# Attention stage: scheduling of the value-output split, the first group's score and transpose steps, and the weight-split lead

A Trainium2 kernel in Tile, reviewed for correctness before it was run.

## The reference

~~~python
import jax, jax.numpy as jnp
from jax import lax
import numpy as np
D_MODEL = 1024
BATCH = 1
SEQ = 256
DEPTH = 2
N_MIXERS = 2
N_HEADS = 16
HEAD_DIM = D_MODEL // N_HEADS
MOBA_BLOCK = 256
MOBA_TOPK = 3
Q_CHUNK = 32
ROPE_THETA = 10000.0
CONV_WIDTH = 3
D_FF = 2816
RMS_EPS = 1e-6
NEG_INF = -1e30
N_CONV_LAYERS = (DEPTH + 1) // 2
N_ATTN_LAYERS = DEPTH // 2
kernel_name = "hybrid_shortconv_moba_convffn"
def rmsnorm(x, g):
    xf = x.astype(jnp.float32)
    var = jnp.mean(xf * xf, axis=-1, keepdims=True)
    return (xf * lax.rsqrt(var + RMS_EPS)).astype(x.dtype) * g
def causal_dwconv(x, w):
    S = x.shape[1]
    xp = jnp.pad(x, ((0, 0), (CONV_WIDTH - 1, 0), (0, 0)))
    y = xp[:, 0:S] * w[0]
    for j in range(1, CONV_WIDTH):
        y = y + xp[:, j:j + S] * w[j]
    return y
def short_conv_mixer(h, w_in, w_conv, w_out):
    bcv = h @ w_in
    b, c, v = jnp.split(bcv, 3, axis=-1)
    return (b * causal_dwconv(c * v, w_conv)) @ w_out
def rope(x, pos):
    half = HEAD_DIM // 2
    inv = ROPE_THETA ** (-jnp.arange(half, dtype=jnp.float32) / half)
    ang = pos.astype(jnp.float32)[:, None] * inv[None, :]
    cos = jnp.cos(ang).astype(x.dtype)
    sin = jnp.sin(ang).astype(x.dtype)
    x1, x2 = x[..., :half], x[..., half:]
    return jnp.concatenate([x1 * cos - x2 * sin, x2 * cos + x1 * sin], axis=-1)
def moba_attention(h, w_qkv, w_o):
    Bsz, S, _ = h.shape
    qkv = (h @ w_qkv).reshape(Bsz, S, 3, N_HEADS, HEAD_DIM)
    q = jnp.transpose(qkv[:, :, 0], (0, 2, 1, 3))
    k = jnp.transpose(qkv[:, :, 1], (0, 2, 1, 3))
    v = jnp.transpose(qkv[:, :, 2], (0, 2, 1, 3))
    pos = jnp.arange(S, dtype=jnp.int32)
    q = rope(q, pos) * (HEAD_DIM ** -0.5)
    k = rope(k, pos)
    n_blocks = -(-S // MOBA_BLOCK)
    pad = n_blocks * MOBA_BLOCK - S
    k = jnp.pad(k, ((0, 0), (0, 0), (0, pad), (0, 0)))
    v = jnp.pad(v, ((0, 0), (0, 0), (0, pad), (0, 0)))
    k_blocks = k.reshape(Bsz, N_HEADS, n_blocks, MOBA_BLOCK, HEAD_DIM)
    v_blocks = v.reshape(Bsz, N_HEADS, n_blocks, MOBA_BLOCK, HEAD_DIM)
    k_mean = jnp.mean(k_blocks.astype(jnp.float32), axis=3).astype(k.dtype)
    topk = min(MOBA_TOPK, n_blocks)
    b_idx = jnp.arange(Bsz)[:, None, None, None]
    h_idx = jnp.arange(N_HEADS)[None, :, None, None]
    block_ids = jnp.arange(n_blocks)
    key_off = jnp.arange(MOBA_BLOCK)
    q_off = jnp.arange(Q_CHUNK)
    def chunk(c):
        q0 = c * Q_CHUNK
        qc = lax.dynamic_slice_in_dim(q, q0, Q_CHUNK, axis=2)
        qpos = q0 + q_off
        own = q0 // MOBA_BLOCK
        gate = jnp.einsum('bhqd,bhnd->bhqn', qc, k_mean).astype(jnp.float32)
        gate = jnp.where((block_ids < own)[None, None, None, :], gate, NEG_INF)
        _, top_i = lax.top_k(gate, topk)
        rank_valid = jnp.arange(topk) < jnp.minimum(own, MOBA_TOPK)
        kg = k_blocks[b_idx, h_idx, top_i]
        vg = v_blocks[b_idx, h_idx, top_i]
        s_sel = jnp.einsum('bhqd,bhqnjd->bhqnj', qc, kg).astype(jnp.float32)
        s_sel = jnp.where(rank_valid[:, None], s_sel, NEG_INF)
        s_sel = s_sel.reshape(Bsz, N_HEADS, Q_CHUNK, topk * MOBA_BLOCK)
        ko = lax.dynamic_slice_in_dim(k, own * MOBA_BLOCK, MOBA_BLOCK, axis=2)
        vo = lax.dynamic_slice_in_dim(v, own * MOBA_BLOCK, MOBA_BLOCK, axis=2)
        s_own = jnp.einsum('bhqd,bhjd->bhqj', qc, ko).astype(jnp.float32)
        kpos = own * MOBA_BLOCK + key_off
        s_own = jnp.where(kpos[None, :] <= qpos[:, None], s_own, NEG_INF)
        p = jax.nn.softmax(jnp.concatenate([s_sel, s_own], axis=-1), axis=-1).astype(v.dtype)
        p_sel = p[..., :topk * MOBA_BLOCK].reshape(Bsz, N_HEADS, Q_CHUNK, topk, MOBA_BLOCK)
        p_own = p[..., topk * MOBA_BLOCK:]
        return (jnp.einsum('bhqnj,bhqnjd->bhqd', p_sel, vg)
                + jnp.einsum('bhqj,bhjd->bhqd', p_own, vo))
    o = lax.map(chunk, jnp.arange(S // Q_CHUNK))
    o = jnp.transpose(o, (1, 0, 3, 2, 4)).reshape(Bsz, S, N_HEADS * HEAD_DIM)
    return o @ w_o
def conv_ffn(h, w_up, w_conv, w_down):
    gu = causal_dwconv(h @ w_up, w_conv)
    g, u = jnp.split(gu, 2, axis=-1)
    return (jax.nn.silu(g) * u) @ w_down
def setup_inputs(seed: int = 0) -> dict:
    key = jax.random.key(seed)
    ks = jax.random.split(key, 16)
    D = D_MODEL
    f32 = jnp.float32
    def nrm(k, shape, scale):
        return jax.random.normal(k, shape, dtype=f32) * scale
    return {
        "x": nrm(ks[0], (BATCH, SEQ, D), 1.0),
        "mix_norm": 1.0 + nrm(ks[1], (DEPTH, D), 0.02),
        "sc_w_in": nrm(ks[2], (N_CONV_LAYERS, D, 3 * D), D ** -0.5),
        "sc_w_conv": nrm(ks[3], (N_CONV_LAYERS, CONV_WIDTH, D), CONV_WIDTH ** -0.5),
        "sc_w_out": nrm(ks[4], (N_CONV_LAYERS, D, D), D ** -0.5),
        "moba_w_qkv": nrm(ks[5], (N_ATTN_LAYERS, D, 3 * D), D ** -0.5),
        "moba_w_o": nrm(ks[6], (N_ATTN_LAYERS, D, D), D ** -0.5),
        "ffn_norm": 1.0 + nrm(ks[7], (DEPTH, D), 0.02),
        "ffn_w_up": nrm(ks[8], (DEPTH, D, 2 * D_FF), D ** -0.5),
        "ffn_w_conv": nrm(ks[9], (DEPTH, CONV_WIDTH, 2 * D_FF), CONV_WIDTH ** -0.5),
        "ffn_w_down": nrm(ks[10], (DEPTH, D_FF, D), D_FF ** -0.5),
        "final_norm": 1.0 + nrm(ks[11], (D,), 0.02),
    }
def reference(x, mix_norm, sc_w_in, sc_w_conv, sc_w_out, moba_w_qkv, moba_w_o,
              ffn_norm, ffn_w_up, ffn_w_conv, ffn_w_down, final_norm):
    for i in range(DEPTH):
        h = rmsnorm(x, mix_norm[i])
        j = i // N_MIXERS
        if i % N_MIXERS == 0:
            x = x + short_conv_mixer(h, sc_w_in[j], sc_w_conv[j], sc_w_out[j])
        else:
            x = x + moba_attention(h, moba_w_qkv[j], moba_w_o[j])
        x = x + conv_ffn(rmsnorm(x, ffn_norm[i]), ffn_w_up[i], ffn_w_conv[i], ffn_w_down[i])
    return rmsnorm(x, final_norm)
_drawn_inputs = setup_inputs
def setup_inputs(seed=0):
    import zlib
    import numpy as np
    out = dict(_drawn_inputs(seed))
    spreads = {}
    factors = {'ffn_norm': 3.469, 'final_norm': 2.827}
    for name, (base, spread) in spreads.items():
        noise = np.random.default_rng([zlib.crc32(name.encode()), seed]).standard_normal(out[name].shape)
        drawn = base * np.exp(spread * noise) if base else spread * noise
        out[name] = __import__('jax').numpy.asarray(drawn.astype(out[name].dtype))
    for name, factor in factors.items():
        out[name] = (out[name] * factor).astype(out[name].dtype)
    return out
~~~

## The kernel before

This version passed the check below.

~~~python
from contextlib import ExitStack
import numpy as np
import concourse.bass as bass
import concourse.tile as tile
from concourse import mybir
from concourse._compat import with_exitstack
F32 = mybir.dt.float32
F32R = mybir.dt.float32r
AF = mybir.ActivationFunctionType
ALU = mybir.AluOpType
P = 128
D = 1024
T = 256
DFF = 2816
NH = 16
HD = 64
ND = D // P
NF = DFF // P
EPS = 1e-6
NEG = -1e30
U = 1024
U0 = 3 * P
LAG_MIX = 3
LAG_FFN = 4
NG = 4
GROUPS = 4
LOADS = 4
SPLITS = 6
NBIG = 14
NT = 10
NPS = 7
WARM = 8
FIRST = [(0,), (1,), (2, 3), (4, 5), (6, 7)]
def weight_plan():
    plan = [("first", n) for n in range(len(FIRST))]
    for j in range(ND):
        if j:
            plan += [("in", 0, 1, j), ("in", 0, 2, j), ("in", 0, 0, j)]
        if j >= LAG_MIX:
            plan.append(("out", 0, j - LAG_MIX))
    plan += [("out", 0, j) for j in range(ND - LAG_MIX, ND)]
    for layer in range(2):
        if layer == 1:
            for g in range(GROUPS):
                plan += [(n, g, half) for n in "qk" for half in range(2)]
                if g in (0, GROUPS - 1):
                    plan += [("v", g // 2, c) for c in range(4)]
            plan += [("o", m) for m in range(ND)]
        for j in range(NF):
            plan += [("up", layer, 0, j), ("up", layer, 1, j)]
            if j >= LAG_FFN:
                plan.append(("down", layer, j - LAG_FFN))
        plan += [("down", layer, j) for j in range(NF - LAG_FFN, NF)]
    return plan
PLAN = weight_plan()
INDEX = {k: i for i, k in enumerate(PLAN)}
NU = len(PLAN)
WIDTH = [U0 * len(FIRST[k[1]]) if k[0] == "first" else U for k in PLAN]
CHUNKS = [[0, 1], [2], [3], [4], [5]]
while CHUNKS[-1][-1] + 1 < NU:
    _s = CHUNKS[-1][-1] + 1
    CHUNKS.append(list(range(_s, min(_s + 2, NU))))
CHUNK_OF = {u: (c, sum(WIDTH[v] for v in us if v < u)) for c, us in enumerate(CHUNKS) for u in us}
CHUNK_WIDTH = [sum(WIDTH[u] for u in us) for us in CHUNKS]
CHUNK_START = [P * sum(CHUNK_WIDTH[:c]) for c in range(len(CHUNKS))]
class InOrder:
    def __init__(self, tc, engine):
        self.tc, self.engine, self.last = tc, engine, None
    def __getattr__(self, name):
        f = getattr(self.engine, name)
        def call(*args, **kw):
            r = f(*args, **kw)
            if self.last is not None:
                self.tc.add_manual_dep(
                    r.ins,
                    self.last.name,
                    mybir.DependencyInfo(
                        mybir.DependencyClass.NoSync, mybir.DependencyReason.DATA
                    ),
                    reason="issue order",
                )
            self.last = r.ins
            return r
        return call
@with_exitstack
def trunk(ctx: ExitStack, tc: tile.TileContext, x, wall, small, ropes, masks, final, out):
    nc = tc.nc
    V, S, G, E, Q = (
        InOrder(tc, e) for e in (nc.vector, nc.scalar, nc.gpsimd, nc.tensor, nc.sync)
    )
    cp = ctx.enter_context(tc.tile_pool(name="cp", bufs=1))
    wp = ctx.enter_context(tc.tile_pool(name="wp", bufs=LOADS))
    ap_ = ctx.enter_context(tc.tile_pool(name="act", bufs=2))
    pp = ctx.enter_context(tc.tile_pool(name="pp", bufs=4, space=bass.MemoryType.PSUM))
    head = cp.tile([P, NG * ND + 2 * T], F32, name="head")
    gn_c = head[:, : NG * ND]
    xt = [head[:, NG * ND :].rearrange("p (a t) -> p a t", a=2)]
    xt += [cp.tile([P, 2, T], F32, name=f"xt{i}") for i in range(1, 4)]
    sm = cp.tile([P, 3 * ND + 2 * 3 * 2 * NF], F32, name="sm")
    rope = cp.tile([P, 3, T], F32, name="rope")
    mk = cp.tile([P, P + T], F32, name="mk")
    ones = cp.tile([P, P], F32, name="ones")
    def gain(i, m):
        return gn_c[:, i * ND + m : i * ND + m + 1]
    def mix_tap(t, j):
        o = t * ND + j
        return sm[:, o : o + 1]
    def ffn_tap(layer, t, half, j):
        o = 3 * ND + ((layer * 3 + t) * 2 + half) * NF + j
        return sm[:, o : o + 1]
    state = {"dma": 0, "split": 0}
    raw, hi, lo = {}, {}, {}
    def load_chunk():
        c = state["dma"]
        state["dma"] += 1
        w = CHUNK_WIDTH[c]
        raw[c] = wp.tile([P, w], F32, name=f"raw{c}", tag="raw", bufs=LOADS)
        s = CHUNK_START[c]
        src = wall[s : s + P * w].rearrange("(p f) -> p f", p=P)
        cuts = [0, U0, w] if c == 0 else [0, w]
        for a, b in zip(cuts, cuts[1:]):
            Q.dma_start(raw[c][:, a:b], src[:, a:b])
    def load_x(queue, a, b):
        o = NG * ND + 2 * T
        if b <= o:
            queue.dma_start(head[:, a:b], x[:, a:b])
        else:
            dst = xt[1 + (a - o) // (2 * T)]
            queue.dma_start(dst, x[:, a:b].rearrange("p (a t) -> p a t", a=2))
    def split_next():
        u = state["split"]
        if u >= NU:
            return
        state["split"] += 1
        c, o = CHUNK_OF[u]
        while state["dma"] <= min(c + LOADS - 1, len(CHUNKS) - 1):
            load_chunk()
        w = WIDTH[u]
        src = raw[c][:, o : o + w]
        hi[u] = wp.tile([P, w], F32R, name=f"hi{u}", tag="hi", bufs=SPLITS)
        lo[u] = wp.tile([P, w], F32R, name=f"lo{u}", tag="lo", bufs=SPLITS)
        if u == 0:
            V.tensor_copy(hi[u], src)
        else:
            S.activation(hi[u], src, AF.Copy)
        V.tensor_sub(lo[u], src, hi[u].bitcast(F32))
    def unit(key):
        u = INDEX[key]
        while state["split"] <= u:
            split_next()
        return hi[u], lo[u]
    tasks = []
    def spawn(*gens):
        tasks.extend(gens)
    def slot(splits=1):
        for _ in range(splits):
            split_next()
        for g in sorted(tasks, key=lambda g: g.__name__ == "rotate"):
            if next(g, StopIteration) is StopIteration:
                tasks.remove(g)
    def bank(name, tag="b"):
        return pp.tile([P, 2, T], F32, name=name, tag=tag, bufs=4)
    class Norm:
        def __init__(self):
            self.xh, self.xl, self.sq, self.total = [None] * ND, [None] * ND, [], None
    def xslice(m):
        return xt[m // 2][:, m % 2, :]
    def square(i, pair, nm):
        nm.sq.append(pair_tile(f"sq{i}_{pair}"))
        S.activation(nm.sq[-1], xt[pair], AF.Square)
    def sum_squares(i, nm):
        a, b, c, d = nm.sq
        V.tensor_add(a, a, b)
        V.tensor_add(c, c, d)
        yield
        V.tensor_add(a, a, c)
        nm.total = half_tile(f"total{i}")
        V.tensor_add(nm.total, a[:, 0, :], a[:, 1, :])
    def scaled(i, ms, nm):
        for m in ms:
            xh = ap_.tile([P, T], F32R, name=f"xh{i}_{m}", tag=f"xh{m}", bufs=1)
            xl = ap_.tile([P, T], F32R, name=f"xl{i}_{m}", tag=f"xl{m}", bufs=1)
            S.activation(xh, xslice(m), AF.Copy, scale=gain(i, m))
            V.scalar_tensor_tensor(
                xl, xslice(m), gain(i, m), xh.bitcast(F32), op0=ALU.mult, op1=ALU.subtract
            )
            nm.xh[m], nm.xl[m] = xh, xl
    def prep(i, pair, nm, splits=2):
        scaled(i, (2 * pair, 2 * pair + 1), nm)
        if pair:
            square(i, pair - 1, nm)
        if pair == 3:
            square(i, pair, nm)
            for _ in range(splits):
                split_next()
            for _ in sum_squares(i, nm):
                pass
    def table(func):
        t = ap_.tile([P, 1], F32, name="table", tag="table", bufs=1)
        S.activation(t, ones[:, 0:1], func)
    def finish_norm(i, nm, squared=False, cols=False, tag="b"):
        ps = bank(f"ss{i}", tag=tag)
        total = nm.total
        E.matmul(ps[:, 0, :], ones, total, start=True, stop=True)
        if cols:
            for t in range(2):
                E.matmul(
                    ps[:, 1, t : t + 1],
                    total[:, t * P : (t + 1) * P],
                    ones[:, 0:1],
                    start=False,
                    stop=True,
                    skip_group_check=True,
                )
        n = T + 2 if cols else T
        rms = ap_.tile([P, T + 2], F32, name=f"rms{i}", tag="rms", bufs=1)
        ss = ps.rearrange("p a t -> p (a t)")[:, :n]
        S.activation(rms[:, :n], ss, AF.Sqrt, bias=eps, scale=1.0 / D)
        nm.r = ap_.tile([P, T + 2], F32, name=f"rstd{i}", tag="rstd", bufs=2)
        V.reciprocal(nm.r[:, :n], rms[:, :n])
        if squared:
            nm.r2 = ap_.tile([P, T], F32, name=f"rstd2{i}", tag="rstd2", bufs=1)
            V.tensor_mul(nm.r2, nm.r[:, :T], nm.r[:, :T])
    def passes(dst, w, a, start, stop):
        wh, wl = w
        ah, al = a
        kw = {"skip_group_check": True}
        E.matmul(dst, wh, ah, start=start, stop=False, **kw)
        E.matmul(dst, wh, al, start=False, stop=False, **kw)
        E.matmul(dst, wl, ah, start=False, stop=stop, **kw)
    def project(dst, w, nm, ks=range(ND), start=True):
        wh, wl = w
        for k in ks:
            s = slice(k * P, (k + 1) * P)
            passes(
                dst, (wh[:, s], wl[:, s]), (nm.xh[k], nm.xl[k]), start=start and k == 0, stop=k == ND - 1
            )
    class Accum:
        def __init__(self, name):
            self.b = [bank(f"{name}{i}", tag="a") for i in range(4)]
        def add(self, key, a, first, last, ms=range(ND)):
            wh, wl = unit(key)
            for m in ms:
                s = slice(m * P, (m + 1) * P)
                passes(
                    self.b[m // 2][:, m % 2, :],
                    (wh[:, s], wl[:, s]),
                    a,
                    start=first and m % 2 == 0,
                    stop=last,
                )
        def finish(self, keys, parts, then):
            for pair in range(4):
                for m in (2 * pair, 2 * pair + 1):
                    for n, (key, a) in enumerate(zip(keys, parts)):
                        self.add(key, a, False, n == len(keys) - 1, [m])
                V.tensor_add(xt[pair], xt[pair], self.b[pair])
                if pair:
                    then(pair - 1)
            then(3)
    class TokenAccum:
        def __init__(self, name):
            self.b = [
                [bank(f"{name}{t}{h}", tag="a").rearrange("p a t -> p (a t)") for h in range(2)]
                for t in range(2)
            ]
        def seed(self):
            for t in range(2):
                for m in range(ND):
                    E.matmul(
                        self.b[t][m // 4][:, m % 4 * P : (m % 4 + 1) * P],
                        xslice(m)[:, t * P : (t + 1) * P],
                        ident,
                        is_transpose=True,
                        start=m % 4 == 0,
                        stop=False,
                        skip_group_check=True,
                    )
        def add(self, key, a, first, last, ts=range(2), hs=range(2)):
            if first:
                self.seed()
            wh, wl = unit(key)
            kw = {"skip_group_check": True}
            for t in ts:
                ah, al = (v[:, t * P : (t + 1) * P] for v in a)
                for h in hs:
                    s = slice(h * 512, (h + 1) * 512)
                    dst = self.b[t][h]
                    E.matmul(dst, ah, wh[:, s], start=False, stop=False, **kw)
                    E.matmul(dst, al, wh[:, s], start=False, stop=False, **kw)
                    E.matmul(dst, ah, wl[:, s], start=False, stop=last, **kw)
        def finish(self, keys, parts, then):
            for t in range(2):
                for h in range(2):
                    for n, (key, a) in enumerate(zip(keys, parts)):
                        self.add(key, a, False, n == len(keys) - 1, [t], [h])
                self.norm(t)
        def norm(self, t):
            ss, rms, r = (
                ap_.tile([P, 3], F32, name=f"{n}4_{t}", tag=f"{n}4", bufs=2)
                for n in ("ss", "rms", "r")
            )
            for h in range(2):
                sq = pair_tile(f"sq4_{t}{h}").rearrange("p a t -> p (a t)")
                S.activation(sq, self.b[t][h], AF.Square, accum_out=ss[:, h : h + 1])
            V.tensor_scalar(ss[:, 2:3], ss[:, 0:1], 1.0 / D, EPS, op0=ALU.mult, op1=ALU.add)
            S.activation(rms[:, 0:1], ss[:, 1:2], AF.Sqrt, bias=ss[:, 2:3], scale=1.0 / D)
            V.reciprocal(r[:, 0:1], rms[:, 0:1])
            for h in range(2):
                s = slice(h * 512, (h + 1) * 512)
                o = pair_tile(f"of{t}{h}").rearrange("p a t -> p (a t)")
                V.scalar_tensor_tensor(
                    o, self.b[t][h], r[:, 0:1], gain_row[:, s], op0=ALU.mult, op1=ALU.mult
                )
                (Q if h else S).dma_start(out[t * P : (t + 1) * P, s], o)
    def split_act(h, l, v):
        S.activation(h, v, AF.Copy)
        V.tensor_sub(l, v, h.bitcast(F32))
    def half_tile(name):
        return ap_.tile([P, T], F32, name=name, tag="t", bufs=NT)
    def pair_tile(name):
        return ap_.tile([P, 2, T], F32, name=name, tag="big", bufs=NBIG)
    def split_tiles(name):
        return tuple(
            ap_.tile([P, T], F32R, name=name + c, tag="ps" + c, bufs=NPS) for c in "hl"
        )
    def taps(y, src, w):
        S.activation(y, src, AF.Copy, scale=w(2))
        V.scalar_tensor_tensor(y[:, 1:], src[:, : T - 1], w(1), y[:, 1:], op0=ALU.mult, op1=ALU.add)
        V.scalar_tensor_tensor(y[:, 2:], src[:, : T - 2], w(0), y[:, 2:], op0=ALU.mult, op1=ALU.add)
    V.memset(ones, 1.0)
    eps = cp.tile([P, 1], F32, name="eps")
    V.memset(eps, EPS)
    o = NG * ND
    load_chunk()
    load_x(S, 0, o + T)
    load_x(S, o + T, o + 2 * T)
    load_chunk()
    load_x(S, o + 2 * T, o + 4 * T)
    load_chunk()
    load_x(Q, o + 4 * T, o + 6 * T)
    load_chunk()
    load_x(Q, o + 6 * T, o + 8 * T)
    Q.dma_start(sm, small)
    ident = mk[:, 0:P]
    causal1 = mk[:, P : P + T]
    causal0 = causal1[:, P:T]
    table(AF.Sqrt)
    busy = bank("busy", tag="a")
    for _ in range(WARM):
        E.matmul(busy[:, 0, :P], ones, ones, start=True, stop=True)
    nm = Norm()
    ys = {}
    def mix_cv(j, cv_ps, out_y):
        cn, cv, y = (half_tile(f"{n}{j}") for n in ("cn", "cv", "y"))
        V.tensor_mul(cn, cv_ps[:, 0, :], nm0.r2)
        V.tensor_mul(cv, cv_ps[:, 1, :], cn)
        yield
        taps(y, cv, lambda t: mix_tap(t, j))
        G.tensor_mul(y, y, nm0.r[:, :T])
        out_y.append(y)
    def mix_b(j, b_ps, in_y, wait=1):
        for _ in range(wait):
            yield
        yb = half_tile(f"yb{j}")
        V.tensor_mul(yb, b_ps[:, 0, :], in_y[0])
        yield
        ys[j] = split_tiles(f"ys{j}")
        split_act(*ys[j], yb)
    nm0 = nm
    cv_ps, b_ps = bank("cv0", tag="a"), bank("b0", tag="a")
    dsts = (cv_ps[:, 0, :], cv_ps[:, 1, :], b_ps[:, 0, :])
    for n, ks in enumerate(FIRST):
        wh, wl = unit(("first", n))
        scaled(0, ks, nm)
        for part, (w, x_) in enumerate(((wh, nm.xh), (wl, nm.xh), (wh, nm.xl))):
            for k in ks:
                for i, dst in enumerate(dsts):
                    c = i * len(ks) + k - ks[0]
                    E.matmul(
                        dst,
                        w[:, c * P : (c + 1) * P],
                        x_[k],
                        start=k == 0 and part == 0 and i != 1,
                        stop=k == 7 and part == 2,
                        skip_group_check=True,
                    )
    square(0, 0, nm)
    square(0, 1, nm)
    split_next()
    split_next()
    square(0, 2, nm)
    square(0, 3, nm)
    split_next()
    sums = sum_squares(0, nm)
    box0, cv0_ps, b0_ps = [], cv_ps, b_ps
    for j in range(1, ND):
        cv_ps, b_ps, box = bank(f"cv{j}"), bank(f"b{j}"), []
        project(cv_ps[:, 0, :], unit(("in", 0, 1, j)), nm)
        if j == 1:
            next(sums)
        slot(1 + (j == 3))
        project(cv_ps[:, 1, :], unit(("in", 0, 2, j)), nm, start=False)
        if j == 1:
            next(sums, None)
        else:
            spawn(mix_cv(j, cv_ps, box))
        slot()
        project(b_ps[:, 0, :], unit(("in", 0, 0, j)), nm)
        if j == 1:
            finish_norm(0, nm, squared=True, tag="a")
            spawn(mix_cv(0, cv0_ps, box0), mix_b(0, b0_ps, box0, 2), mix_cv(1, cv_ps, box))
        spawn(mix_b(j, b_ps, box, 1 + (j == 1)))
        slot()
        if j >= LAG_MIX:
            if j == LAG_MIX:
                acc = Accum("mo")
            acc.add(("out", 0, j - LAG_MIX), ys[j - LAG_MIX], j == LAG_MIX, False)
            slot()
    for j in range(ND - LAG_MIX, ND - 2):
        acc.add(("out", 0, j), ys[j], False, False)
        slot()
    while tasks:
        slot(0)
    nm = Norm()
    acc.finish(
        [("out", 0, j) for j in (ND - 2, ND - 1)],
        [ys[j] for j in (ND - 2, ND - 1)],
        lambda pair: prep(1, pair, nm),
    )
    def ffn(layer, nm, i, then):
        acc, ps = (TokenAccum if then is None else Accum)(f"fo{layer}"), {}
        gus = {}
        def whole(j):
            gn, y = pair_tile(f"gn{layer}_{j}"), pair_tile(f"gy{layer}_{j}")
            s, p = half_tile(f"s{layer}_{j}"), half_tile(f"p{layer}_{j}")
            V.tensor_mul(gn, gus[j], nm.r[:, None, :T].to_broadcast([P, 2, T]))
            yield
            for h in range(2):
                taps(y[:, h, :], gn[:, h, :], lambda t: ffn_tap(layer, t, h, j))
            yield
            S.activation(s, y[:, 0, :], AF.Silu)
            V.tensor_mul(p, s, y[:, 1, :])
            yield
            ps[j] = split_tiles(f"ps{layer}_{j}")
            split_act(*ps[j], p)
        for j in range(NF):
            if layer == 0 and j == 2:
                Q.dma_start(rope, ropes)
                Q.dma_start(mk, masks)
            gu = gus[j] = bank(f"gu{layer}_{j}")
            wg, wu = unit(("up", layer, 0, j)), unit(("up", layer, 1, j))
            if j == 0:
                for ks in ((0, 1), (2, 3), (4, 5), (6, 7)):
                    project(gu[:, 0, :], wg, nm, ks)
                    project(gu[:, 1, :], wu, nm, ks, start=False)
                slot()
                slot()
            else:
                project(gu[:, 0, :], wg, nm)
                slot()
                project(gu[:, 1, :], wu, nm, start=False)
                if j == 1:
                    finish_norm(i, nm)
                    table(AF.Silu)
                    spawn(whole(0))
                spawn(whole(j))
                slot()
            if j >= LAG_FFN:
                acc.add(("down", layer, j - LAG_FFN), ps[j - LAG_FFN], j == LAG_FFN, False)
                slot()
        for j in range(NF - LAG_FFN, NF - 2):
            acc.add(("down", layer, j), ps[j], False, False)
            slot()
        while tasks:
            slot(0)
        table(AF.Sqrt)
        acc.finish(
            [("down", layer, j) for j in (NF - 2, NF - 1)],
            [ps[j] for j in (NF - 2, NF - 1)],
            then,
        )
    nm2 = Norm()
    ffn(0, nm, 1, lambda pair: prep(2, pair, nm2))
    nm = nm2
    vt = [cp.tile([P, NH, HD], F32, name=f"vt{t}") for t in range(2)]
    qkr, probs, pts, os_, held = {}, {}, {}, {}, []
    def rotate(n, g, i, ps):
        a, b = pair_tile(f"{n}a{g}"), pair_tile(f"{n}b{g}")
        V.tensor_mul(a, ps[0][:, i : i + 1, :].to_broadcast([P, 2, T]), rope[:, 1:3, :])
        yield
        V.tensor_mul(b, ps[1][:, i : i + 1, :].to_broadcast([P, 2, T]), rope[:, 0:2, :])
        V.tensor_add(a, a, b)
        qkr[n, g] = a
    def group(g):
        ps = [bank(f"qk{g}_0"), None]
        for i, n in enumerate("qk"):
            if g == 0 and i == 0:
                ps[1] = bank(f"qk{g}_1")
                units = [unit((n, g, half)) for half in range(2)]
                for ks in ((0, 1), (2, 3), (4, 5), (6, 7)):
                    for half in range(2):
                        project(ps[half][:, 0, :], units[half], nm, ks)
            for half in range(2):
                if ps[half] is None:
                    ps[half] = bank(f"qk{g}_{half}")
                if g or i:
                    project(ps[half][:, i, :], unit((n, g, half)), nm, start=i == 0)
                if half == 0:
                    (held.append if g == 0 else spawn)(rotate(n, g, i, ps))
                slot()
                yield
    def v_stage(half):
        vps = [bank(f"v{half}_{t}").rearrange("p a t -> p (a t)") for t in range(2)]
        for c in range(4):
            wh, wl = unit(("v", half, c))
            for k2 in range(2):
                k = 2 * c + k2
                s = slice(k2 * 512, (k2 + 1) * 512)
                for t in range(2):
                    ts_ = slice(t * P, (t + 1) * P)
                    kw = {"skip_group_check": True}
                    E.matmul(vps[t], nm.xh[k][:, ts_], wh[:, s], start=k == 0, stop=False, **kw)
                    E.matmul(vps[t], nm.xl[k][:, ts_], wh[:, s], start=False, stop=False, **kw)
                    E.matmul(vps[t], nm.xh[k][:, ts_], wl[:, s], start=False, stop=k == 7, **kw)
            if c == 3:
                spawn(evac_v(half, vps))
            slot()
            yield
    def evac_v(half, vps):
        for t in range(2):
            S.activation(
                vt[t][:, half * 8 : half * 8 + 8, :],
                vps[t].rearrange("p (h d) -> p h d", d=HD),
                AF.Copy,
                scale=nm.r[:, T + t : T + t + 1],
            )
        yield
    SPANS = ((0, T, 1), (T, T + P, 0))
    def scores(g):
        q, k = qkr.pop(("q", g)), qkr.pop(("k", g))
        ps = [bank(f"s{g}_{h}", tag="a").rearrange("p a t -> p (a t)") for h in range(4)]
        for half in range(2):
            for c0, c1, t in SPANS:
                for h in range(4):
                    rows = slice(32 * h, 32 * h + 32)
                    E.matmul(
                        ps[h][:, c0:c1],
                        q[rows, half, t * P : (t + 1) * P],
                        k[rows, half, : c1 - c0],
                        start=half == 0 and t == 1,
                        stop=half == 1,
                        skip_group_check=True,
                    )
        spawn(softmax(g, ps))
    def softmax(g, ps):
        sm = [pair_tile(f"sm{g}_{h}").rearrange("p a t -> p (a t)") for h in range(4)]
        mx, nmx, sums, inv = (
            ap_.tile([P, 8], F32, name=f"{n}{g}", tag=n) for n in ("mx", "nmx", "sums", "inv")
        )
        parts = [(2 * h + t, h, slice(c0, c1)) for h in range(4) for c0, c1, t in SPANS]
        for c, h, cols in parts:
            V.tensor_tensor_reduce(
                sm[h][:, cols], ps[h][:, cols], causal1 if c % 2 else causal0,
                op0=ALU.add, op1=ALU.max, scale=1.0, scalar=NEG, accum_out=mx[:, c : c + 1],
            )
            if c % 4 == 2:
                two = slice(2 * h - 2, 2 * h + 2)
                V.tensor_scalar(nmx[:, two], mx[:, two], -(HD**-0.5), None, op0=ALU.mult)
        yield
        for c, h, cols in parts:
            v = sm[h][:, cols]
            S.activation(
                v, v, AF.Exp, bias=nmx[:, c : c + 1], scale=HD**-0.5, accum_out=sums[:, c : c + 1]
            )
        yield
        V.reciprocal(inv, sums)
        for c, h, cols in parts:
            v = sm[h][:, cols]
            V.tensor_scalar(v, v, inv[:, c : c + 1], None, op0=ALU.mult)
        probs[g] = sm
    def transpose(g):
        sm = probs.pop(g)
        pts[g] = []
        for h in range(4):
            pt = bank(f"pt{g}_{h}", tag="a").rearrange("p a t -> p (a t)")
            E.transpose(pt[:, 0:P], sm[h][:, T : T + P], ident)
            E.transpose(pt[:, P:T], sm[h][:, 0:P], ident)
            E.transpose(pt[:, T : T + P], sm[h][:, P:T], ident)
            sb = pair_tile(f"ptsb{g}_{h}").rearrange("p a t -> p (a t)")[:, : T + P]
            S.activation(sb, pt[:, : T + P], AF.Copy)
            pts[g].append(sb)
    def values(g):
        pt = pts.pop(g)
        o = bank(f"o{g}")
        for e in range(2):
            for t in range(2):
                for h in (2 * e, 2 * e + 1):
                    E.matmul(
                        o[h % 2 * HD : (h % 2 + 1) * HD, e, t * P : T],
                        vt[t][:, 4 * g + h, :],
                        pt[h][:, T * t : T * t + (T if t == 0 else P)],
                        start=e == 0 and t == 0,
                        stop=t == 1,
                        skip_group_check=True,
                    )
        hl = [ap_.tile([P, 2, T], F32R, name=f"o{c}{g}", tag=f"o{c}{g}", bufs=1) for c in "hl"]
        split_act(*hl, o)
        for e in range(2):
            os_[2 * g + e] = tuple(v[:, e, :] for v in hl)
    def stage(*gens):
        for g in gens:
            yield from g
    split_next()
    steps = stage(group(0), v_stage(0))
    for n, _ in enumerate(steps):
        if n == 2:
            finish_norm(2, nm, cols=True)
            V.tensor_mul(rope, rope, nm.r[:, None, :T].to_broadcast([P, 3, T]))
            spawn(*held)
            table(AF.Exp)
        if n == 6:
            scores(0)
    for g in range(1, GROUPS):
        last = g == GROUPS - 1
        steps = stage(group(g), *([v_stage(1)] if last else []))
        for n, _ in enumerate(steps):
            if n == 2 and g == 1:
                transpose(0)
            if n == 0 and g > 1:
                scores(g - 1)
                values(g - 2)
            if n == 3 and g > 1:
                transpose(g - 1)
            if n == 4:
                scores(g)
    transpose(GROUPS - 1)
    values(GROUPS - 2)
    def part(m, ps, ks):
        wh, wl = unit(("o", m))
        for k in ks:
            s = slice(k * P, (k + 1) * P)
            passes(
                ps[:, m % 2, :],
                (wh[:, s], wl[:, s]),
                os_[k],
                start=m % 2 == 0 and k == 0,
                stop=k == ND - 1,
            )
    nm = Norm()
    for pair in range(4):
        ps = bank(f"ao{pair}")
        if pair == 0:
            part(0, ps, range(4))
            values(GROUPS - 1)
            part(0, ps, (4, 5))
            part(1, ps, range(6))
            slot()
            part(0, ps, (6, 7))
            part(1, ps, (6, 7))
            table(AF.Sqrt)
            slot()
        else:
            for m in (2 * pair, 2 * pair + 1):
                part(m, ps, range(ND))
                slot()
        V.tensor_add(xt[pair], xt[pair], ps)
        prep(3, pair, nm, splits=0)
    gain_row = cp.tile([P, D], F32, name="gain_row")
    Q.dma_start(gain_row, final.to_broadcast([P, D]))
    ffn(1, nm, 3, None)
def shape_constants():
    half = HD // 2
    inv = np.float32(10000.0) ** (-np.arange(half, dtype=np.float32) / np.float32(half))
    ang = np.arange(T, dtype=np.float32)[:, None] * inv.astype(np.float32)[None, :]
    cos, sin = np.cos(ang).T, np.sin(ang).T
    c4, s4 = np.concatenate([cos] * 4, 0), np.concatenate([sin] * 4, 0)
    ropes = np.stack([-s4, c4, s4], 1).astype(np.float32)
    masks = np.zeros((P, P + T), np.float32)
    masks[:, :P] = np.eye(P)
    row, col = np.arange(P)[:, None], np.arange(P)[None, :]
    masks[:, 2 * P : 3 * P] = np.where(col <= row, 0.0, NEG)
    return ropes, masks
def kernel(**inputs):
    import concourse.bacc as bacc
    from concourse.bass_utils import run_bass_kernel_spmd
    a = {k: np.asarray(v) for k, v in inputs.items()}
    def columns(w, c):
        return w[:, c].reshape(ND, P, len(c)).transpose(1, 0, 2)
    def head_columns(base, g, half):
        h = base + 4 * g * HD + np.arange(4 * HD).reshape(4, 2, HD // 2)
        return h[:, half].reshape(-1)
    def weight(key):
        kind = key[0]
        if kind == "first":
            w = a["sc_w_in"][0].reshape(ND, P, 3, ND, P)[list(FIRST[key[1]]), :, :, 0, :]
            return w[:, :, [1, 2, 0]].transpose(1, 2, 0, 3)
        if kind == "in":
            return columns(a["sc_w_in"][0], key[2] * D + key[3] * P + np.arange(P))
        if kind == "out":
            return a["sc_w_out"][0][key[2] * P : (key[2] + 1) * P]
        if kind == "up":
            return columns(a["ffn_w_up"][key[1]], key[2] * DFF + key[3] * P + np.arange(P))
        if kind == "down":
            return a["ffn_w_down"][key[1]][key[2] * P : (key[2] + 1) * P]
        if kind == "v":
            w = a["moba_w_qkv"][0][:, 2 * D + key[1] * 512 : 2 * D + (key[1] + 1) * 512]
            return w.reshape(ND, P, 512)[2 * key[2] : 2 * key[2] + 2].transpose(1, 0, 2)
        if kind in "qk":
            return columns(a["moba_w_qkv"][0], head_columns(D * "qk".index(kind), *key[1:]))
        return columns(a["moba_w_o"][0], key[1] * P + np.arange(P))
    units = [np.ascontiguousarray(weight(k)).reshape(P, -1) for k in PLAN]
    wall = np.concatenate(
        [np.concatenate([units[u] for u in us], 1).reshape(-1) for us in CHUNKS]
    )
    gains = np.stack([a["mix_norm"][0], a["ffn_norm"][0], a["mix_norm"][1], a["ffn_norm"][1]])
    small = np.concatenate(
        [a["sc_w_conv"][0].reshape(3 * ND, P), a["ffn_w_conv"].reshape(2 * 3 * 2 * NF, P)]
    ).T
    ropes, masks = shape_constants()
    x = a["x"][0].T.reshape(ND, P, T).transpose(1, 0, 2).reshape(P, ND * T)
    arrays = {
        "x": np.concatenate([gains.reshape(NG * ND, P).T, x], 1),
        "wall": wall,
        "small": small,
        "ropes": ropes,
        "masks": masks,
        "final": a["final_norm"].reshape(1, D),
    }
    arrays = {k: np.ascontiguousarray(v) for k, v in arrays.items()}
    nc = bacc.Bacc("TRN2", target_bir_lowering=False, num_devices=1)
    args = [
        nc.dram_tensor(n, v.shape, mybir.dt.from_np(v.dtype), kind="ExternalInput").ap()
        for n, v in arrays.items()
    ]
    args.append(nc.dram_tensor("out", (T, D), F32, kind="ExternalOutput").ap())
    with tile.TileContext(nc) as tc:
        trunk(tc, *args)
    r = run_bass_kernel_spmd(nc, [arrays], core_ids=[0])
    got = np.asarray(r.results[0]["out"])
    return np.ascontiguousarray(got.reshape(1, T, D))
~~~

## The change

The change takes the PSUM evacuation of each head group's attention output off the point where it is computed and runs it as a task in the next slot, so it interleaves with the softmax and rotation work. The last two groups still evacuate at once, because the output projection reads them straight away. Group 0's scores and transposes each move one step later, and one extra weight split ahead of the attention stage is dropped. The arithmetic is meant to stay the same, with only the issue order changing.

~~~diff
--- before.py
+++ after.py
@@ -589,9 +589,9 @@
             E.transpose(pt[:, T : T + P], sm[h][:, P:T], ident)
             sb = pair_tile(f"ptsb{g}_{h}").rearrange("p a t -> p (a t)")[:, : T + P]
             S.activation(sb, pt[:, : T + P], AF.Copy)
             pts[g].append(sb)
-    def values(g):
+    def values(g, now=False):
         pt = pts.pop(g)
         o = bank(f"o{g}")
         for e in range(2):
             for t in range(2):
@@ -604,39 +604,41 @@
                         stop=t == 1,
                         skip_group_check=True,
                     )
         hl = [ap_.tile([P, 2, T], F32R, name=f"o{c}{g}", tag=f"o{c}{g}", bufs=1) for c in "hl"]
-        split_act(*hl, o)
         for e in range(2):
             os_[2 * g + e] = tuple(v[:, e, :] for v in hl)
+        def split_values():
+            split_act(*hl, o)
+            yield
+        spawn(split_values())
+        if now:
+            next(tasks[-1])
     def stage(*gens):
         for g in gens:
             yield from g
-    split_next()
     steps = stage(group(0), v_stage(0))
     for n, _ in enumerate(steps):
         if n == 2:
             finish_norm(2, nm, cols=True)
             V.tensor_mul(rope, rope, nm.r[:, None, :T].to_broadcast([P, 3, T]))
             spawn(*held)
             table(AF.Exp)
-        if n == 6:
+        if n == 7:
             scores(0)
     for g in range(1, GROUPS):
         last = g == GROUPS - 1
         steps = stage(group(g), *([v_stage(1)] if last else []))
         for n, _ in enumerate(steps):
-            if n == 2 and g == 1:
-                transpose(0)
             if n == 0 and g > 1:
                 scores(g - 1)
                 values(g - 2)
-            if n == 3 and g > 1:
+            if n == 3:
                 transpose(g - 1)
             if n == 4:
                 scores(g)
     transpose(GROUPS - 1)
-    values(GROUPS - 2)
+    values(GROUPS - 2, True)
     def part(m, ps, ks):
         wh, wl = unit(("o", m))
         for k in ks:
             s = slice(k * P, (k + 1) * P)
@@ -651,9 +653,9 @@
     for pair in range(4):
         ps = bank(f"ao{pair}")
         if pair == 0:
             part(0, ps, range(4))
-            values(GROUPS - 1)
+            values(GROUPS - 1, True)
             part(0, ps, (4, 5))
             part(1, ps, range(6))
             slot()
             part(0, ps, (6, 7))
~~~

## The check

The check is the build for the chip, then a run in the instruction-level simulator with its race detector on. The run must end, and the outputs must be finite and agree with the reference within bounds. The ways it can end:

A. it passes
B. a data race: two accesses to the same memory (SBUF, PSUM or DRAM) that nothing orders, a PSUM bank conflict among them
C. a semaphore race: a wait that different increments can meet, or an increment or clear that is not ordered with a wait and can change what the wait sees
D. deadlock or hang: instructions wait on each other for ever, whether the build finds the cycle, the simulator stops, or the run times out
E. NaN or inf turns up in an output or on the way
F. wrong values: finite, but they differ from the reference by more than the check allows
G. a read of memory that was never written or still holds another tile's data, or an access out of bounds
H. the build refuses the kernel: no space, an operand or instruction that the hardware rules do not allow, or a check of the builder such as low-precision accumulation
I. the chip stops the program with an error

## The review, before the run

All cross-engine ordering comes from Tile, and each engine's issue order from the `InOrder` edges; both follow trace order. The questions are therefore whether each reader is traced after its writer, and whether trace order fits the slots of each tag. If it does, no slot deadlock can arise.

**Deferred split against its readers (least trusted place).** `os_[2 * g + e]` now holds views of `hl` before anything writes them, so the split must be traced before `part` reads them.
- `values(0)` runs at g=2, n=0, and the slot before n=1 executes `split_act`.
- `values(1)` runs at g=3, n=0, and its split comes in the slot before n=1.
- `values(GROUPS - 2, True)` and `values(GROUPS - 1, True)` call `next(tasks[-1])`. `spawn` extends the list, so `tasks[-1]` is the new generator and the split happens at once.
- `part(0, ps, range(4))` reads groups 0 and 1. `(4, 5)` reads group 2, and `(6, 7)` reads group 3 after its split.

A generator that has already run its body ends at the next slot and is removed, so the split never runs twice. `hl` and `o` are locals of each `values` call, so the closure binds the right tiles. The `oh`/`ol` tags are unique per group.

**PSUM tag "b", 4 banks.** At g=2 the trace writes `qk2_0`, then `o0`, then `qk2_1`, and only then reaches the slot that frees `o0`. That is three live banks. The rotations of group 1 finished at its n=3 slot, so `qk1_*` are free. At g=3 the count is the same, and `o1` is freed before `v1_0` and `v1_1` are opened at n=4. The tail keeps its old order.

**PSUM tag "a", 4 banks.** `s0_*` are opened at n=7 and read by the softmax reductions in the g=1, n=0 slot. `pt0_*` are opened at n=3 and copied out in the same call. `s1_*` follow at g=2, n=0. Each set of four is fully read in the trace before the next set opens.

**Step counts.** `stage(group(0), v_stage(0))` yields 4 + 4 times, so n=7 exists and `scores(0)` runs exactly once. Group 0's held rotations finish in the n=4 slot, so `qkr` has both entries. `softmax(0)` advances in the g=1 slots n=0, 1 and 2, and the third sets `probs[0]`. `transpose(0)` at n=3 therefore finds it, and `values(0)` at g=2, n=0 finds `pts[0]`. For groups 1 and 2, scores at n=0 give softmax steps in slots 1, 2 and 3, and the transpose at n=3 comes after the third. For group 3, scores at n=4 use slots 5 to 7, before the final `transpose`.

**Tag "big", 14 slots.** The peak in this area is about seven to eight: two rotated tiles, four softmax tiles turning into four `ptsb`, one next-group rotation and a transient `b`. The later `scores(0)` only lengthens the lives of `qa0` and `ka0`.

**Weight splits.** The lead is 4 entering attention, where it was 5. Each unit is matched by one slot, so it stays near 4 with 6 `hi`/`lo` buffers. `ffn(0)` already ran with lead 4. If the lead ever ran short, `unit` splits on demand through `while state["split"] <= u`. Chunk loading is driven by the split index and keeps its order.

**Value path.** `evac_v(0)` is traced in the n=7 slot, well before `values(0)` reads `vt`. `rope` is multiplied by the norm before the held rotations run.

**Accumulation flags.** The matmuls in `values` are untouched. `start` on e=0, t=0 clears the bits of the bank in the quadrants each head writes, and e=1 then overwrites columns whose bits are clear, as the Trainium skill's page "PSUM — Partial Sum Buffer" describes. Nothing else writes an `o` bank before its deferred read, because the bank is not released until both split instructions finish.

**Numerics, shapes and dtypes.** The operands and operations are the same ones, so values do not change.

Chances: A 94%, B 1%, C 0.5%, D 1.5%, E 0.5%, F 1%, G 1%, H 0.4%, I 0.1%.

Forecast: A

## The result

The version passed the check. It also gave the right result on a Trainium2 chip.

## An earlier try

An earlier version of this change read memory that it had not written, or went out of bounds:

~~~text
RuntimeError: Attempt to read data for sbuf tensor oh2_4701 (id: 664) accessed memory that's uninitialized
~~~

From that version to this one:

~~~diff
--- before.py
+++ after.py
@@ -590,7 +590,7 @@
             sb = pair_tile(f"ptsb{g}_{h}").rearrange("p a t -> p (a t)")[:, : T + P]
             S.activation(sb, pt[:, : T + P], AF.Copy)
             pts[g].append(sb)
-    def values(g):
+    def values(g, now=False):
         pt = pts.pop(g)
         o = bank(f"o{g}")
         for e in range(2):
@@ -611,6 +611,8 @@
             split_act(*hl, o)
             yield
         spawn(split_values())
+        if now:
+            next(tasks[-1])
     def stage(*gens):
         for g in gens:
             yield from g
@@ -635,7 +637,7 @@
             if n == 4:
                 scores(g)
     transpose(GROUPS - 1)
-    values(GROUPS - 2)
+    values(GROUPS - 2, True)
     def part(m, ps, ks):
         wh, wl = unit(("o", m))
         for k in ks:
@@ -652,7 +654,7 @@
         ps = bank(f"ao{pair}")
         if pair == 0:
             part(0, ps, range(4))
-            values(GROUPS - 1)
+            values(GROUPS - 1, True)
             part(0, ps, (4, 5))
             part(1, ps, range(6))
             slot()
~~~

## Which parts matter

Each of these was run through the same check:

- the change without its part at lines 608 to 611 (from `split_act(*hl, o)`) of the kernel before: passed the check
- the change without its part at lines 614 to 622 (from `split_next()`) of the kernel before: passed the check

## Why

The riskiest place is the read of `os_` in `part`. `values` now fills `os_[2 * g + e]` with views of `hl` before any instruction has written `hl`. Tile derives its ordering from the order of the traced instructions, so the split must be traced before the first matmul that reads those views.

For groups 0 and 1 a slot supplies the split. `values(0)` runs in the body of g=2, n=0, and `values(1)` in the body of g=3, n=0. The `slot()` in the next step of `group` advances every task. Both splits are therefore traced long before `part(0, ps, range(4))`.

For group 2 no slot comes in time. After `values(GROUPS - 2, True)` the trace goes through `part(0, ps, range(4))`, then `values(GROUPS - 1, True)`, then `part(0, ps, (4, 5))`. The first `slot()` comes only after `part(1, ps, range(6))`. What orders the write before the read is `next(tasks[-1])`: `spawn` extends the list, so the last task is the new generator, and its `split_act(*hl, o)` is traced at once.

The earlier try decides this point. It lacked the `now` argument and the run stopped on `oh2_4701`. The name comes from `name=f"o{c}{g}"` with c = "h" and g = 2, which is the tile that `part(0, ps, (4, 5))` reads. Its split was still waiting in `tasks`.

By the same count, the `True` on `values(GROUPS - 1, True)` is not needed for this ordering: the `slot()` before `part(0, ps, (6, 7))` would have traced that split. A version with `True` on group 2 alone was not run.

A generator advanced early is not run twice. It is suspended at its `yield`, and the next slot receives `StopIteration` and removes it.

The second place is the count of softmax steps. `softmax` sets `probs[g]` in its third advance.
- **Group 0:** `scores(0)` at n=7 gives advances in the g=1 slots n=0, 1 and 2. The body of n=3 then pops `probs`, one step to spare.
- **Groups 1 and 2:** scores at n=0 give slots n=1, 2 and 3. The transpose follows in the body of n=3 with nothing to spare. A transpose at n=2 would find no entry in `probs` and fail with a `KeyError` (not run).
- **Group 3:** scores at n=4 use slots 5, 6 and 7, again with nothing to spare before `transpose(GROUPS - 1)`.

`group(0)` and `v_stage(0)` yield four times each, so n=7 is the last trip. A test for n=8 would never call `scores(0)` (not run).

The third place is the PSUM banks with tag "b". At g=2 the live banks are `qk2_0`, `o0` and `qk2_1`, three of four. The slot that ends the n=1 step frees `o0`. At g=3, `o1` is free before `v_stage(1)` opens two banks at n=4.

The dropped `split_next()` lowers the lead of split weights from 5 to 4, within `SPLITS = 6`. `unit` would split on demand if the lead ran out.

The two runs with a part left out both passed. One kept the evacuation in place; the other kept the extra split and `scores(0)` at n=6. Neither part is needed for correctness, and each works without the other.

The evidence does not settle whether the new order is faster, because no timing is shown. Moving the transpose of group 0 alone was not run either.

## On a chip

The version gave the right result on a Trainium2 chip, so little is left open for these inputs. The skill page "PSUM — Partial Sum Buffer" says that two engines in one bank and quadrant at once are not arbitrated and raise an error, and the deferred reads of the `o` banks depend on Tile's ordering there. The speed on the chip rests on nothing shown.

## The review in hindsight

The review forecast A, which was right. The deciding step is in its least trusted place: "`spawn` extends the list, so `tasks[-1]` is the new generator and the split happens at once." It checked each group's split against the `part` call that reads it. That is the very place where the earlier try read `oh2_4701` before it was written.

Its step counts also hold. It placed the third softmax advance before each `transpose`, and it counted three live "b" banks at g=2 and g=3. The lead it gave for the weight splits, 4 where it was 5, agrees with a count of slots against units from the start of the kernel: three splits after the `first` units, one more at `slot(1 + (j == 3))`, and one for one after that. The passing run with `split_next()` and n=6 kept fits that reading.

No real flaw stands out.

## What to carry to other kernels

When a write is moved into a deferred task, list every reader of its tile and find the slot that runs the task before that reader. Look hardest at the end of the loop, where the usual slot may not come: the earlier try passed through the loop's groups and failed at group 2 in the tail. Handing out views of a tile does not write it, and a framework that orders by trace does not make a read wait for a write that is traced after it.
